# A change to a kernel

A Trainium2 kernel in Tile for eight cores. Each change is traced through the code before it is run; then its result is given, and at the end why.

## The inputs

From the reference program:

~~~python
D_MODEL = 1024
BATCH = 1
SEQ = 1024
DEPTH = 1
DEC_BATCH = 1
DEC_SEQ = 512
PAST_LEN = 128
M_HEADS = 4
M_HEAD_DIM = 256
M_WIDTH = M_HEADS * M_HEAD_DIM
M_CHUNK = 128
M_CONV = 3
A_PATTERNS = ((128, 1), (512, 4), (2048, 16))
N_GROUPS = 3
A_HEADS = 8
A_HEAD_DIM = 64
A_WIDTH = A_HEADS * A_HEAD_DIM
A_QBLOCK = 64
N_BUCKETS = 32
MAX_DISTANCE = 1024
EPS = 1e-6
N_BRANCHES = 2
IN_SPLITS = (2 * M_WIDTH, M_WIDTH, M_WIDTH, M_WIDTH, 2 * M_HEADS, 2 * M_HEADS,
             3 * N_GROUPS * A_WIDTH, A_WIDTH, N_BRANCHES * D_MODEL)
IN_COLS = sum(IN_SPLITS)
kernel_name = "hybrid_mlstm_dilated_attn_encoder"
_drawn_inputs = setup_float32
def setup_float32(seed: int = 0) -> dict:
    key = jax.random.key(0)
    ks = jax.random.split(key, 14)
    f32 = jnp.float32
    nrm = lambda k_, shape: jax.random.normal(k_, shape, f32)
    return {
        "x_prompt": nrm(ks[0], (BATCH, SEQ, D_MODEL)),
        "x_sample": nrm(ks[1], (DEC_BATCH, DEC_SEQ, D_MODEL)),
        "pre_norm_w": 1.0 + 0.1 * nrm(ks[2], (DEPTH, D_MODEL)),
        "w_in": nrm(ks[3], (DEPTH, D_MODEL, IN_COLS)) * D_MODEL ** -0.5,
        "m_conv_w": nrm(ks[4], (DEPTH, M_CONV, 2 * M_WIDTH)) * M_CONV ** -0.5,
        "m_conv_b": 0.01 * nrm(ks[5], (DEPTH, 2 * M_WIDTH)),
        "m_igate_b": 0.1 * nrm(ks[6], (DEPTH, 2, M_HEADS)),
        "m_fgate_b": jnp.linspace(3.0, 6.0, M_HEADS, dtype=f32)[None, None, :] + 0.1 * nrm(ks[7], (DEPTH, 2, M_HEADS)),
        "m_head_norm_w": 1.0 + 0.1 * nrm(ks[8], (DEPTH, M_HEADS, M_HEAD_DIM)),
        "w_proj_m": nrm(ks[9], (DEPTH, M_WIDTH, D_MODEL)) * M_WIDTH ** -0.5,
        "w_proj_a": nrm(ks[10], (DEPTH, A_WIDTH, D_MODEL)) * A_WIDTH ** -0.5,
        "w_out": nrm(ks[11], (DEPTH, D_MODEL, D_MODEL)) * D_MODEL ** -0.5,
        "post_norm_w": 1.0 + 0.1 * nrm(ks[12], (DEPTH, D_MODEL)),
        "rel_bias_table": 0.5 * nrm(ks[13], (N_BUCKETS, N_GROUPS, A_HEADS)),
    }
def setup_float32(seed=0):
    import zlib
    import numpy as np
    out = dict(_drawn_inputs(seed))
    spreads = {}
    factors = {'m_conv_b': 8.0, 'm_igate_b': 42.989}
    for name, (base, spread) in spreads.items():
        noise = np.random.default_rng([zlib.crc32(name.encode()), seed]).standard_normal(out[name].shape)
        drawn = base * np.exp(spread * noise) if base else spread * noise
        out[name] = __import__('jax').numpy.asarray(drawn.astype(out[name].dtype))
    for name, factor in factors.items():
        out[name] = (out[name] * factor).astype(out[name].dtype)
    return out
def setup_inputs():
    return {k: jnp.asarray(v).astype(jnp.bfloat16) for k, v in setup_float32(0).items()}
~~~

## The kernel

This version passes the check below. Parts that the changes do not touch are left out, as marked.

~~~python
import functools
import math
import ml_dtypes
import numpy as np
import concourse.bass as bass
from concourse import mybir
from concourse.kernels.custom_comms.operand import DstId, remote_transfer
from concourse.libnrt import PhysicalAddress, get_dma_mask_from_physical, logical_to_physical_core_id
from concourse.masks import make_identity
F32 = mybir.dt.float32
BF = mybir.dt.bfloat16
AF = mybir.ActivationFunctionType
ALU = mybir.AluOpType
AX = mybir.AxisListType
NEG = -1.0e30
EPS = 1e-6
RG = [list(range(8))]
def input_shard_spec():
    return {}
def _bucket(rel):
    nb, exact, md = 16, 8, 1024
    n = np.abs(rel)
    large = exact + (np.log(np.maximum(n, 1) / exact) / math.log(md / exact) * (nb - exact)).astype(np.int32)
    large = np.minimum(large, nb - 1)
    return (rel > 0).astype(np.int32) * nb + np.where(n < exact, n, large)
BT = [(0, -64, 1, 1), (0, 64, 1, 1), (1, 0, 1, 4), (1, -128, 1, 4), (1, 128, 1, 4), (2, 0, 2, 16), (2, 0, 4, 16)]
def _onehot():
    oh = np.zeros((33, 7 * 256), np.float32)
    for i, (g, shift, sp, dil) in enumerate(BT):
        for u in range(255):
            d = 127 - u + shift
            if d % sp == 0 and abs(d // sp) <= 64:
                oh[int(_bucket(np.array(d // sp * dil))), i * 256 + u] = 1.0
            else:
                oh[32, i * 256 + u] = NEG
    return oh
BQ_TYPES = (0, 1, 2, 4, 3, 2, 5, 6)
@functools.cache
def _pair_plan(slot):
    phys = [logical_to_physical_core_id(lg, slot, trn_type="TRN2") for lg in range(128)]
    out = {}
    for lg, ps in enumerate(phys):
        pd = phys[lg ^ 1]
        out[ps] = (pd, get_dma_mask_from_physical(ps, pd))
    return out
@functools.cache
def _gather_plan(slot):
    phys = [logical_to_physical_core_id(lg, slot, trn_type="TRN2") for lg in range(128)]
    out = {}
    for lg, ps in enumerate(phys):
        first = lg - lg % 8
        masks = [get_dma_mask_from_physical(phys[first + r], phys[first]) for r in range(8)]
        out[ps] = (lg % 8, phys[first], masks[lg % 8], sum(bin(m).count("1") for m in masks))
    return out
def sl(base, n, st):
    return slice(base, base + (n - 1) * st + 1, st)
def kernel(tc, ins, outs):
    nc = tc.nc
    pid = nc.partition_id()
    hd = pid // 2
    xp, xs_, w = ins["x_prompt"], ins["x_sample"], ins["w_in"]
# ... lines 62 to 64 left out
    with es:
        P = es.enter_context(tc.sbuf_pool(name="sb", bufs=1))
        R1 = es.enter_context(tc.sbuf_pool(name="r1", bufs=1))
        R2 = es.enter_context(tc.sbuf_pool(name="r2", bufs=1))
        R3 = es.enter_context(tc.sbuf_pool(name="r3", bufs=1))
        W2 = es.enter_context(tc.sbuf_pool(name="wk", bufs=2))
        PS = es.enter_context(tc.psum_pool(name="ps", bufs=1))
        def psum(tag, shape=(128, 512), dt=F32, bufs=None):
            return PS.tile(list(shape), dt, tag=tag, bufs=bufs, name="ps_" + tag)
        acc = lambda shape=(128, 512), dt=F32: psum("acc", shape, dt, 2)
        gen = lambda shape=(128, 512), dt=F32: psum("gen", shape, dt, 4)
        pop = lambda shape=(128, 512), dt=F32: psum("po", shape, dt, 2)
        hmp = gen
        x3 = [R2.tile([128, 4, 1024], BF, name=f"x3_{g}", offset=8192 * g) for g in range(3)]
        def loadx(g):
            src = (xp[0, 512 * g:512 * g + 512, :] if g < 2 else xs_[0, :, :]).rearrange("(b p) d -> p b d", p=128)
            for b in range(4):
                nc.sync.dma_start(out=x3[g][:, b, :], in_=src[:, b, :])
        loadx(0)
        wvm = P.tile([128, 8, 132], BF, name="wvm", tag="wvm")
        nc.sync.dma_start(out=wvm[:, :, 0:128], in_=wk[:, :, bass.ds(pid * 128 + 2048, 128)])
        wif = P.tile([128, 8, 16], BF, name="wif")
        nc.sync.dma_start(out=wif[:], in_=wk[:, :, 5120:5136])
        loadx(1)
        wqm = R3.tile([128, 8, 2, 128], BF, name="wqm", offset=12320)
# ... lines 90 to 93 left out
        wqkA = P.tile([128, 8, 6, 64], BF, name="wqkA", tag="wqkA")
# ... lines 95 to 97 left out
        wvA = P.tile([128, 8, 4, 64], BF, name="wvA", tag="wvA")
        for i, c0 in enumerate((9744, 5136 + 6 * 512, 5136 + 7 * 512, 5136 + 8 * 512)):
            nc.sync.dma_start(out=wvA[:, :, i, :], in_=wk[:, :, bass.ds(pid * 64 + c0, 64)])
        wgo = P.tile([128, 8, 4, 128], BF, name="wgo", tag="wgo")
        for i, c0 in enumerate((3072, 4096, 10256, 11280)):
            nc.sync.dma_start(out=wgo[:, :, i, :], in_=wk[:, :, bass.ds(pid * 128 + c0, 128)])
        prewb = P.tile([128, 8], BF, name="prewb")
# ... lines 105 to 118 left out
        ident = P.tile([128, 128], BF, name="ident")
        nc.scalar.dma_start(out=ident[:], in_=identd[:, :])
        cstf = P.tile([128, 3, 128], F32, name="cstf")
        nc.scalar.dma_start(out=cstf[:].rearrange("p a b -> p (a b)"), in_=cstd[:, :])
        identf = cstf[:, 2, :]
        Jm = P.tile([128, 4, 128], BF, name="Jm")
        nc.scalar.dma_start(out=Jm[:].rearrange("p a b -> p (a b)"), in_=cb3d[:, :])
        J = Jm[:, 0, :]
        mask = Jm[:, 1:3, :]
        S2 = Jm[:, 3, 0:64]
        nhalf = P.tile([128, 16], F32, name="nhalf")
        nc.gpsimd.memset(nhalf[:], -0.5)
        prew = P.tile([128, 8], F32, name="prew")
        nc.vector.tensor_copy(prew[:], prewb[:])
        qkT = P.tile([65, 6, 1536], BF, name="qkT", tag="qkT")
# ... lines 134 to 136 left out
        xT = R1.tile([128, 8, 1536], BF, name="xT", offset=0)
        ss = P.tile([128, 12], F32, name="ss")
        rst = P.tile([128, 12], F32, name="rst")
        vaug = P.tile([128, 12, 130], BF, name="vaug")
        nc.gpsimd.memset(vaug[:, :, 128:130], 1.0)
        IFt = P.tile([128, 12, 4], F32, name="IFt")
        ones1 = P.tile([1, 128], F32, name="ones1")
        onesc = P.tile([128, 1], F32, name="onesc")
        OFF = (1, 513, 1027)
        pre = R3.tile([128, 2, 1540], BF, name="pre", offset=0)
        c1 = R3.tile([128, 2, 1536], BF, name="c1", offset=6176)
        def proj(wt, g, M=128):
            ps = acc()
            for k in range(8):
                nc.tensor.matmul(ps[0:M, :], lhsT=wt(k), rhs=xT[:, k, g * 512:(g + 1) * 512], start=k == 0, stop=k == 7)
            return ps
        def xnorm(g):
            for h2 in range(2):
                ts = slice(4 * g + 2 * h2, 4 * g + 2 * h2 + 2)
                for b in (2 * h2, 2 * h2 + 1):
                    t = 4 * g + b
                    jk = W2.tile([128, 1024], BF, name="junk", tag="tf", bufs=3)
# ... lines 159 to 176 left out
        def vif(g):
            for t0, n in ((4 * g, 3), (4 * g + 3, 1)):
                ps = acc((128, 3, 132))
                for j in range(n):
                    t = t0 + j
                    for k in range(8):
                        nc.tensor.matmul(ps[:, j, :], lhsT=xT[:, k, t * 128:(t + 1) * 128], rhs=wvm[:, k, :], start=k == 0, stop=k == 7)
                nc.scalar.copy(vaug[:, t0:t0 + n, 0:128], ps[:, 0:n, 0:128])
                nc.vector.tensor_tensor(IFt[:, t0:t0 + n, :], ps[:, 0:n, 128:132], gbb[:].unsqueeze(1).to_broadcast([128, n, 4]), ALU.add)
        def qkm(g):
            for i in range(2):
                ps = proj(lambda k: wqm[:, k, i, :], g)
                nc.vector.tensor_copy(pre[:, i, OFF[g]:OFF[g] + 512], ps[:])
                nc.scalar.activation(c1[:, i, g * 512:(g + 1) * 512], ps[:], AF.Identity, scale=cw[:, i, 1:2], bias=cb[:, i:i + 1])
        xnorm(0)
        gbb = P.tile([128, 4], BF, name="gbb")
        cw = P.tile([128, 2, 3], F32, name="cw")
        cb = P.tile([128, 2], F32, name="cb")
# ... lines 195 to 199 left out
        tab = P.tile([33, 3], BF, name="tab")
        nc.vector.memset(tab[32:33, :], 1.0)
        nc.gpsimd.dma_start(out=tab[0:32, :], in_=ins["rel_bias_table"][:, :, bass.ds(pid, 1)])
        hw = P.tile([128, 1], F32, name="hw")
# ... lines 204 to 206 left out
        ohb = P.tile([33, 1792], BF, name="ohb", tag="ohb")
# ... lines 208 to 221 left out
        qkx = [P.tile([128, 2, 1536], BF, name=f"qkx{i}", tag=f"qkx{i}") for i in range(2)]
        mine, oth = qkx
        for i in (1, 0):
            for s0, n, o in ((0, 1024, 1), (1024, 512, 1027)):
                t0 = W2.tile([128, 1024], BF, name="cv0", tag="tf", bufs=3)
                t2 = W2.tile([128, 1024], BF, name="cv2", tag="tf", bufs=3)
# ... lines 228 to 243 left out
        LI = P.tile([128, 64], F32, name="LI")
        LF = P.tile([128, 64], F32, name="LF")
# ... lines 246 to 249 left out
        ab = P.tile([128, 2, 12], F32, name="ab")
# ... lines 251 to 259 left out
        Bc = P.tile([128, 64], F32, name="Bc")
        nc.vector.tensor_copy(Bc[:], psb[:, 0:64])
        A = P.tile([128, 64], F32, name="A")
# ... lines 263 to 265 left out
        Ar = P.tile([64, 128], F32, name="Ar")
        nc.vector.tensor_copy(Ar[:], psr[:])
        G = P.tile([64, 128], F32, name="G")
        nc.vector.tensor_tensor_scan(G[0:32, :], Ar[0:32, :], Ar[0:32, :], -3e38, ALU.max, ALU.max)
        nc.vector.tensor_tensor_scan(G[32:64, ::-1], Ar[32:64, ::-1], Ar[32:64, ::-1], -3e38, ALU.max, ALU.max)
        Gl = P.tile([64, 1], F32, name="Gl")
# ... lines 272 to 276 left out
        gl = P.tile([1, 2, 64], F32, name="gl")
        nc.vector.tensor_copy(gl[:], psl[0:1, :, :])
        mn = P.tile([1, 64], F32, name="mn")
        mr = P.tile([1, 2, 64], F32, name="mr")
# ... lines 281 to 292 left out
        mb = P.tile([128, 2, 64], F32, name="mb")
        nc.vector.tensor_copy(mb[:].rearrange("p a b -> p (a b)"), psm[:, 0:128])
        mc = P.tile([64, 1], F32, name="mc")
        nc.vector.tensor_copy(mc[:], psm[0:64, 128:129])
        M = P.tile([64, 128], F32, name="M")
        nc.vector.tensor_scalar(M[:], G[:], mc[:], None, ALU.max)
        NW = P.tile([128, 128], BF, name="NW")
# ... lines 300 to 303 left out
        ex = P.tile([128, 4, 64], F32, name="ex")
# ... lines 305 to 312 left out
        A16 = P.tile([128, 64], F32, name="A16")
        nc.vector.tensor_scalar(A16[:], A[:], -LN16, None, ALU.add)
        vu = P.tile([128, 12, 2, 130], BF, name="vu", tag="vu")
# ... lines 316 to 319 left out
        E = R2.tile([128, 12, 2, 128], BF, name="E", offset=9728)
        for g in range(3):
            for d in range(2):
                ps = hmp((128, 4, 128))
                for j in range(4):
                    c = 32 * d + 4 * g + j
                    nc.tensor.matmul(ps[:, j, :], lhsT=S2[:, c:c + 1].to_broadcast([128, 128]), rhs=NW[:], start=True, stop=False)
                    nc.tensor.matmul(ps[:, j, :], lhsT=ident[:], rhs=mask[:, d, :], start=False, stop=True)
                for j in range(4):
                    c = 32 * d + 4 * g + j
                    nc.scalar.activation(E[:, 4 * g + j, d, :], ps[:, j, :], AF.Exp, bias=A16[:, c:c + 1])
        for a in range(3):
            for g in range(3):
                ps = proj(lambda k: wqkA[:, k, 2 * a:2 * a + 2, :].rearrange("p a b -> p (a b)"), g)
                nc.scalar.activation(qT[0:64, a, g * 512:(g + 1) * 512], ps[0:64, :], AF.Copy, scale=0.125)
                nc.vector.tensor_copy(kT[0:64, a, g * 512:(g + 1) * 512], ps[64:128, :])
        frd = nc.dram_tensor("frd", [2048], BF)
        frow = R3.tile([1, 1792], BF, name="frow", offset=0)
        for a, b, g in ((0, 512, 0), (512, 1024, 1), (1024, 1280, 1), (1280, 1792, 2)):
            ps = gen()
            nc.tensor.matmul(ps[0:1, 0:b - a], lhsT=tab[:, g:g + 1], rhs=ohb[:, a:b], start=True, stop=True)
            nc.scalar.copy(frow[:, a:b], ps[0:1, 0:b - a])
        nc.scalar.dma_start(out=frd[0:1792].unsqueeze(0), in_=frow[:])
        Bf = P.tile([128, 7, 128], BF, name="Bf")
        nc.scalar.dma_start(out=Bf[:], in_=bass.AP(tensor=frd, offset=0, ap=[[1, 128], [256, 7], [1, 128]]))
        BQ = P.tile([128, 8, 128], BF, name="BQ", tag="BQ")
        for h4 in range(2):
            ps = gen((128, 4, 128))
            for j in range(4):
                nc.tensor.matmul(ps[:, j, :], lhsT=Bf[:, BQ_TYPES[h4 * 4 + j], :], rhs=J, start=True, stop=True)
            nc.scalar.copy(BQ[:, h4 * 4:h4 * 4 + 4, :], ps[:])
        BQf = BQ[:].rearrange("p a b -> p (a b)")
        mg = P.tile([128, 36], BF, name="mg")
        colinfo = []
        maxq = []
        def maxitem(*a):
            maxq.append((len(colinfo), *a))
            colinfo.append((a[1], a[2], a[0]))
        def domax(col, g, qb, st, kb, n, b0):
            ps = gen((128, 256))
            nc.tensor.matmul(ps[:, 0:n], lhsT=qT[0:64, g, sl(qb, 128, st)], rhs=kT[0:64, g, sl(kb, n, st)], start=True, stop=True)
            jk = W2.tile([128, 256], BF, name="mxj")
            nc.vector.tensor_tensor_reduce(jk[:, 0:n], ps[:, 0:n], BQf[:, b0:b0 + n], 1.0, -3e38, ALU.add, ALU.max, mg[:, col:col + 1])
        for s0, n in ((0, 1024), (1024, 512)):
            nb = n // 128
            for q in range(nb):
                lo, hi = (64 if q == 0 else 0), (192 if q == nb - 1 else 256)
                maxitem(0, s0 + 128 * q, 1, s0 + 128 * q - 64 + lo, hi - lo, lo)
            if n == 1024:
                for r in range(4):
                    for i in range(2):
                        maxitem(1, r + 512 * i, 4, r, 256, 256 if i == 0 else 512)
                for r in range(8):
                    maxitem(2, r, 8, r, 128, 768)
            else:
                for r in range(4):
                    maxitem(1, s0 + r, 4, s0 + r, 128, 256)
                for r in range(4):
                    maxitem(2, s0 + r, 4, s0 + r, 128, 896)
        def maxrows(rg):
            t0 = rg * 512
            prev = None
            for g in range(3):
                ps = gen()
                for c, (base, st, cg) in enumerate(colinfo):
                    if cg != g or (base >= 1024) != (rg == 2):
                        continue
                    last = base + 127 * st
                    if last < t0 or base >= t0 + 512:
                        continue
                    i0 = 0 if base >= t0 else (t0 - base + st - 1) // st
                    i1 = min(128, (t0 + 511 - base) // st + 1)
                    nc.tensor.matmul(ps[0:1, sl(base + i0 * st - t0, i1 - i0, st)], lhsT=mg[:, c:c + 1], rhs=ident[:, i0:i1], start=True, stop=True)
                cur = W2.tile([1, 512], BF, name="mrow", tag="to")
                if prev is None:
                    nc.scalar.copy(cur[:], ps[0:1, :])
                else:
                    nc.vector.tensor_tensor(cur[:], ps[0:1, :], prev[:], ALU.max)
                prev = cur
            nc.vector.tensor_scalar(qT[64:65, :, t0:t0 + 512], prev[:].unsqueeze(1).to_broadcast([1, 3, 512]), -1.0, None, ALU.mult)
        vt = []
        vidx = {}
        def addv(key, base, st, n):
            vidx[key] = len(vt)
            vt.append((key[0], base, st, n))
        for s0, n in ((0, 1024), (1024, 512)):
            for j in range(n // 128 + 1):
                lo = max(0, 128 * j - 64)
                hi = min(n, 128 * j + 64)
                addv((0, s0, j), s0 + lo, 1, hi - lo)
        for r in range(4):
# ... lines 411 to 417 left out
        NV = len(vt)
        V = R2.tile([128, NV, 128], BF, name="V", offset=0)
        nc.gpsimd.memset(V[:, :, 64:128], 2.0)
        azs = P.tile([64, 1536], BF, name="azs", tag="azs")
        v0T = R3.tile([64, 1536], BF, name="v0T", offset=6176)
        def azv(g):
            cs = slice(g * 512, (g + 1) * 512)
            ps = proj(lambda k: wvA[:, k, 0:2, :].rearrange("p a b -> p (a b)"), g)
            nc.scalar.copy(v0T[:, cs], ps[64:128, :])
            ta = W2.tile([64, 512], BF, name="ta", tag="ta")
            nc.scalar.activation(ta[:], ps[0:64, :], AF.Tanh, scale=0.5)
            nc.vector.scalar_tensor_tensor(azs[:, cs], ta[:], 1.0, ps[0:64, :], ALU.add, ALU.mult)
        g0full = [i for i in range(NV) if vt[i][0] == 0 and vt[i][3] == 128]
        g0half = [i for i in range(NV) if vt[i][0] == 0 and vt[i][3] == 64]
        def vevac(ids, rows, ps):
            j = 0
            while j < len(ids):
                e = j + 1
                while e < len(ids) and ids[e] == ids[e - 1] + 1:
                    e += 1
                nc.vector.tensor_copy(V[0:rows, ids[j]:ids[e - 1] + 1, 0:64], ps[0:rows, j:e, :])
                j = e
        def g0v():
            for ids, rows in ((g0full, 128), (g0half, 64)):
                ps = gen((128, 16, 64), BF)
                for j, i in enumerate(ids):
                    nc.tensor.transpose(ps[0:rows, j, :], v0T[:, sl(vt[i][1], rows, 1)], ident[0:64, 0:64])
                vevac(ids, rows, ps)
        rest = [i for i in range(NV) if vt[i][0] > 0]
        def vrest(a):
            ids = rest[a:a + 8]
            ps = acc((128, 8, 64))
            for j, i in enumerate(ids):
                g, base, st, n = vt[i]
                for k in range(8):
                    nc.tensor.matmul(ps[:, j, :], lhsT=xT[:, k, sl(base, n, st)], rhs=wvA[:, k, 1 + g, :], start=k == 0, stop=k == 7)
            vevac(ids, 128, ps)
        qc = lambda kk, cs: qkx[kk][:, 0, cs]
        kc = lambda kk, cs: qkx[kk][:, 1, cs]
        kt = R2.tile([128, 12, 2, 128], BF, name="kt", offset=9728 + 6144)
        for c2 in range(6):
# ... lines 459 to 464 left out
        Pm = P.tile([128, 12, 2, 128], BF, name="Pm")
        for c4 in range(3):
# ... lines 467 to 472 left out
            sc = W2.tile([128, 4, 128], BF, name="sc", tag="to")
# ... lines 474 to 476 left out
        hsum = P.tile([128, 12, 128], F32, name="hsum")
        hss = [P.tile([128, n], F32, name=f"hss{n}") for n in (8, 4)]
        written = set()
        C32, Cb = {}, {}
        def step(cpair, first, last):
            nm = W2.tile([128, 2, 130], F32, name="nm")
            for d, c in enumerate(cpair):
                col = 32 * d + c
                cs = slice(c * 128, (c + 1) * 128)
                ps = hmp((128, 2, 130))
                nc.tensor.matmul(ps[:, 0, :], lhsT=Pm[:, c, d, :], rhs=vaug[:, c, :], start=True, stop=True)
                if first:
                    nc.scalar.copy(nm[:, d, :], ps[:, 0, :])
                else:
                    for j in range(2):
                        nc.tensor.matmul(ps[:, 1, :], lhsT=qc(j, cs), rhs=Cb[d][:, j, :], start=j == 0, stop=j == 1)
                    wc = W2.tile([128, 130], F32, name="wc")
                    nc.scalar.activation(wc[:], ps[:, 1, :], AF.Copy, scale=ex[:, 3, col:col + 1])
                    nc.vector.tensor_tensor(nm[:, d, :], ps[:, 0, :], wc[:], ALU.add)
                if not last:
                    pc = hmp((128, 2, 130))
                    for j in range(2):
                        nc.tensor.matmul(pc[:, j, :], lhsT=kt[:, c, j, :], rhs=vu[:, c, d, :], start=True, stop=True)
                    cn = W2.tile([128, 2, 130], F32, name=f"C{d}")
                    cbn = W2.tile([128, 2, 130], BF, name=f"Cb{d}")
                    if first:
                        nc.vector.tensor_copy(cn[:], pc[:])
                    else:
                        nc.vector.scalar_tensor_tensor(cn[:], C32[d][:], ex[:, 1, col:col + 1], pc[:], ALU.mult, ALU.add)
                    nc.scalar.copy(cbn[:], cn[:])
                    C32[d], Cb[d] = cn, cbn
            f_, b_ = cpair
            thr = ex[:, 2, sl(f_, 2, 32 + b_ - f_)]
            rd = W2.tile([128, 2], F32, name="rd")
            nc.vector.scalar_tensor_tensor(rd[:], nm[:, :, 128], -1.0, thr, ALU.mult, ALU.max)
            nc.vector.tensor_tensor(rd[:], nm[:, :, 128], rd[:], ALU.max)
            nc.vector.reciprocal(rd[:], rd[:])
            for d, c in enumerate(cpair):
                if c not in written:
                    nc.vector.tensor_scalar(hsum[:, c, :], nm[:, d, 0:128], rd[:, d:d + 1], None, ALU.mult)
                    written.add(c)
                else:
                    nc.vector.scalar_tensor_tensor(hsum[:, c, :], nm[:, d, 0:128], rd[:, d:d + 1], hsum[:, c, :], ALU.mult, ALU.add)
                    jk = W2.tile([128, 128], BF, name="hjunk")
                    nc.scalar.activation(jk[:], hsum[:, c, :], AF.Square, accum_out=hss[c // 8][:, c % 8:c % 8 + 1])
        steps = [((c0 + s_, c0 + n - 1 - s_), s_ == 0, s_ == n - 1) for c0, n in ((0, 8), (8, 4)) for s_ in range(n)]
        GT = [P.tile([128, 8, 2, 128], BF, name="GTp"), P.tile([128, 8, 2, 64], BF, name="GTs")]
        YA = P.tile([64, 8, 192], BF, name="YA", tag="YA")
        def slotview(t, g):
            return t[:, 4 * g:4 * g + 4, 0:128] if g < 2 else t[:, :, 128:192]
        def pv_(ap, g):
            return ap.rearrange("p (a b) -> p a b", a=4 if g < 2 else 8)
        po = {}
        kq = []
        def kmajor(*a):
            kq.append((dokm, a))
        def dokm(batch, rows, bts):
            nb_ = len(batch)
            ps = gen((128, 4, 128))
            for i, (g, kb, kst, vi, qb, qs) in enumerate(batch):
                nc.tensor.matmul(ps[0:rows, i, :], lhsT=kT[0:65, g, sl(kb, rows, kst)], rhs=qT[0:65, g, sl(qb, 128, qs)], start=True, stop=False)
                bt, j0 = bts[i]
                nc.tensor.matmul(ps[0:rows, i, :], lhsT=J[:, j0:j0 + rows], rhs=Bf[:, bt, :], start=False, stop=True)
            pt = W2.tile([128, 4, 128], BF, name="pt", bufs=3)
            nc.scalar.activation(pt[0:rows, 0:nb_, :], ps[0:rows, 0:nb_, :], AF.Exp)
            for i, (g, kb, kst, vi, qb, qs) in enumerate(batch):
                for i0, i1 in ([(0, 64), (64, 128)] if qs == 8 else [(0, 128)]):
                    t = qb + i0 * qs
                    rg = t // 512
                    nc.tensor.matmul(po[rg][:, sl(t - rg * 512, i1 - i0, qs)], lhsT=V[0:rows, vi, :], rhs=pt[0:rows, i, i0:i1],
                                     start=rg in startset, stop=False, skip_group_check=True)
                    startset.discard(rg)
        startset = set()
        def openpo(rgs):
            for rg in rgs:
                po[rg] = pop()
                startset.add(rg)
        def closepo(rgs):
            for g in rgs:
                row = W2.tile([1, 512], F32, name="drow", tag="tf", bufs=3)
                nc.scalar.copy(row[:], po[g][64:65, :])
                psd = gen((128, 4))
                for q_ in range(4):
                    nc.tensor.matmul(psd[:, q_:q_ + 1], lhsT=row[:, q_ * 128:(q_ + 1) * 128], rhs=ones1[:, 0:1], start=True, stop=True)
                rdc = W2.tile([128, 4], F32, name="rdc")
                rdh = W2.tile([128, 2, 4], BF, name="rdh")
# ... lines 563 to 565 left out
                psr_ = gen()
                for q_ in range(4):
                    for h2 in range(2):
                        nc.tensor.matmul(psr_[0:64, q_ * 128:(q_ + 1) * 128], lhsT=rdh[:, h2, q_:q_ + 1].to_broadcast([128, 64]), rhs=ident[:], start=h2 == 0, stop=h2 == 1)
                azr = W2.tile([64, 512], BF, name="azr", tag="ta")
                nc.vector.tensor_tensor(azr[:], psr_[0:64, :], azs[:, g * 512:(g + 1) * 512], ALU.mult)
                nc.vector.tensor_tensor(slotview(YA, g), pv_(po[g][0:64, :], g), pv_(azr[:], g), ALU.mult)
        for s0, n in ((0, 1024), (1024, 512)):
            nb = n // 128
            rgs = [0, 1] if n == 1024 else [2]
            kq.append((openpo, (rgs,)))
            for a in range(0, nb - 1, 4):
                bl = [(0, s0 + 128 * q + 64, 1, vidx[(0, s0, q + 1)], s0 + 128 * q, 1) for q in range(a, min(a + 4, nb - 1))]
                kmajor(bl, 128, [(1, 0)] * len(bl))
            ql = nb - 1
            kmajor([(0, s0 + n - 64, 1, vidx[(0, s0, nb)], s0 + 128 * ql, 1), (0, s0, 1, vidx[(0, s0, 0)], s0, 1)], 64, [(1, 0), (0, 64)])
            for a in range(1, nb, 4):
                bl = [(0, s0 + 128 * q - 64, 1, vidx[(0, s0, q)], s0 + 128 * q, 1) for q in range(a, min(a + 4, nb))]
                kmajor(bl, 128, [(0, 0)] * len(bl))
            if n == 1024:
                for r in range(4):
                    bl, bt = [], []
                    for i in range(2):
                        for j in range(2):
                            bl.append((1, r + 512 * j, 4, vidx[(1, 0, r, j)], r + 512 * i, 4))
                            bt.append((2 + (0 if i == j else (1 if j < i else 2)), 0))
                    kmajor(bl, 128, bt)
                for r0 in (0, 4):
                    kmajor([(2, r, 8, vidx[(2, 0, r)], r, 8) for r in range(r0, r0 + 4)], 128, [(5, 0)] * 4)
            else:
                kmajor([(1, s0 + r, 4, vidx[(1, s0, r, 0)], s0 + r, 4) for r in range(4)], 128, [(2, 0)] * 4)
                kmajor([(2, s0 + r, 4, vidx[(2, s0, r)], s0 + r, 4) for r in range(4)], 128, [(6, 0)] * 4)
            kq.append((closepo, (rgs,)))
        def exch(dst, src, pat, rep):
            with tc.collective(replica_groups=RG, shared_outs=[dst], sems=1) as cc:
                (rv,) = cc.sems
                inc = cc.remote_dma_broadcast_einops(dst, src, remote_sem=rv, **{("repeat" if rep else "rearrange"): pat})
                cc.wait_inc(rv, inc, acquire=[dst])
        oz = P.tile([128, 1536], BF, name="oz", tag="ohb")
        YM = [P.tile([128, 8, 128], BF, name="YMp", tag="wvm"), P.tile([128, 8, 64], BF, name="YMs")]
        def ozu(g):
            cs = slice(g * 512, (g + 1) * 512)
            ps = proj(lambda k: wgo[:, k, 0, :], g)
            to = W2.tile([128, 512], BF, name="to")
            nc.scalar.activation(to[:], ps[:], AF.Tanh, scale=0.5)
            nc.vector.tensor_scalar(to[:], to[:], 1.0, hw[:], ALU.add, ALU.mult)
            ps = proj(lambda k: wgo[:, k, 1, :], g)
            tz = W2.tile([128, 512], BF, name="tz")
            nc.scalar.activation(tz[:], ps[:], AF.Tanh, scale=0.5)
            nc.vector.scalar_tensor_tensor(tz[:], tz[:], 1.0, ps[:], ALU.add, ALU.mult)
            nc.vector.tensor_tensor(oz[:, cs], to[:], tz[:], ALU.mult)
        YMv = lambda g: YM[0][:, 4 * g:4 * g + 4, :] if g < 2 else YM[1][:]
        def hnorm(g):
            cs = slice(g * 512, (g + 1) * 512)
            ps = gen((128, 4, 128), BF)
            for j in range(4):
                c = 4 * g + j
                hn = W2.tile([128, 128], BF, name="hn")
                nc.vector.tensor_scalar(hn[:], hsum[:, c, :], hrs[:, c:c + 1], None, ALU.mult)
                nc.tensor.transpose(ps[:, j, :], hn[:], ident[:])
            nc.vector.tensor_tensor(YMv(g), pv_(ps[:].rearrange("p a b -> p (a b)"), g), pv_(oz[:, cs], g), ALU.mult)
        fill = [lambda g=g: azv(g) for g in range(3)] + [g0v] + [lambda a=a: vrest(a) for a in range(0, len(rest), 8)]
        nfill = len(fill)
        for i, it in enumerate(maxq):
            domax(*it)
            if i % 5 == 4 and fill:
                fill.pop(0)()
            if i == 23:
                maxrows(0)
                maxrows(1)
        while fill:
            fill.pop(0)()
        maxrows(2)
        GR = [P.tile([128, 8, 2, 128], BF, name="GRp"), P.tile([128, 8, 2, 64], BF, name="GRs", tag="BQ")]
        wpa = P.tile([128, 4, 1024], BF, name="wpa", tag="wqkA")
        nc.sync.dma_start(out=wpa[:], in_=ins["w_proj_a"][0, :, :].rearrange("(r p) d -> p r d", p=128))
        wpm = R3.tile([128, 8, 1024], BF, name="wpm", offset=0)
        nc.sync.dma_start(out=wpm[:], in_=ins["w_proj_m"][0, :, :].rearrange("(r p) d -> p r d", p=128))
        fin = P.tile([128, 3, 1024], BF, name="fin", tag="vu")
        xo, xo2, pw = fin[:, 0, :], fin[0:64, 1, :], fin[:, 2, :]
        nc.sync.dma_start(out=xo, in_=xp[0, bass.ds(pid * 128, 128), :])
        nc.sync.dma_start(out=xo2, in_=xs_[0, bass.ds(pid * 64, 64), :])
        nc.sync.dma_start(out=pw, in_=ins["post_norm_w"][0, :].partition_broadcast(128))
        def gates(g):
            t = GT[0] if g < 2 else GT[1]
            for i in range(2):
                ps = proj(lambda k: wgo[:, k, 2 + i, :], g)
                dst = t[:, 4 * g:4 * g + 4, i, :] if g < 2 else t[:, :, i, :]
                nc.scalar.activation(dst, pv_(ps[:], g), AF.Tanh, scale=0.5)
        mg2 = [P.tile([128, 8, n], BF, name=f"mg2_{n}", tag="azs" if n == 128 else "ohm") for n in (128, 64)]
        def pa(pi, t0, n):
            per = 512 // n
            for j0 in range(0, 8, per):
                ps = acc((128, per, n))
                for j in range(j0, j0 + per):
                    for r in range(4):
                        nc.tensor.matmul(ps[:, j - j0, :], lhsT=wpa[:, r, j * 128:(j + 1) * 128], rhs=YAr[:, 2 * r, t0:t0 + n], start=r == 0, stop=r == 3)
                nc.vector.scalar_tensor_tensor(mg2[pi][:, j0:j0 + per, :], GR[pi][:, j0:j0 + per, 1, :], 1.0, ps[:], ALU.add, ALU.mult)
        def pm(pi, n):
            per = 512 // n
            for j0 in range(0, 8, per):
                ps = acc((128, per, n))
                for j in range(j0, j0 + per):
                    for r in range(8):
                        nc.tensor.matmul(ps[:, j - j0, :], lhsT=wpm[:, r, j * 128:(j + 1) * 128], rhs=YMr[pi][:, r, :], start=r == 0, stop=r == 7)
                tm = W2.tile([128, per, n], BF, name="tm", tag="tz")
                nc.vector.scalar_tensor_tensor(tm[:], GR[pi][:, j0:j0 + per, 0, :], 1.0, ps[:], ALU.add, ALU.mult)
                nc.vector.tensor_tensor(mg2[pi][:, j0:j0 + per, :], mg2[pi][:, j0:j0 + per, :], tm[:], ALU.add)
        def wout(pi, n, xr, yt):
            pss = []
            fs = W2.tile([128, 2], F32, name="fs")
            for hf in range(2):
                ps = pop()
                for j in range(8):
                    nc.tensor.matmul(ps[0:n, :], lhsT=mg2[pi][:, j, :], rhs=wo[:, j, hf * 512:(hf + 1) * 512], start=j == 0, stop=j == 7)
                jk = W2.tile([128, 512], BF, name="fjunk", tag="ta")
                nc.scalar.activation(jk[0:n, :], ps[0:n, :], AF.Square, accum_out=fs[0:n, hf:hf + 1])
                pss.append(ps)
            rs = W2.tile([128, 1], F32, name="frs")
            nc.vector.tensor_tensor(rs[0:n, :], fs[0:n, 0:1], fs[0:n, 1:2], ALU.add)
            nc.vector.tensor_scalar(rs[0:n, :], rs[0:n, :], 1.0 / 1024, 4 * EPS, ALU.mult, ALU.add)
            nc.gpsimd.tensor_tensor(rs[0:n, :], rs[0:n, :], nhalf[0:n, 0:1], ALU.pow)
            t0_ = W2.tile([128, 512], BF, name="tf0", tag="to")
            t1_ = W2.tile([128, 512], BF, name="tf1", tag="to")
            nc.scalar.activation(t0_[0:n, :], pss[0][0:n, :], AF.Copy, scale=rs[0:n, :])
            nc.vector.scalar_tensor_tensor(t1_[0:n, :], pss[1][0:n, :], rs[0:n, :], pw[0:n, 512:1024], ALU.mult, ALU.mult)
            nc.vector.tensor_tensor(yt[:, 512:1024], t1_[0:n, :], xr[:, 512:1024], ALU.add)
            nc.vector.tensor_tensor(t0_[0:n, :], t0_[0:n, :], pw[0:n, 0:512], ALU.mult)
            nc.vector.tensor_tensor(yt[:, 0:512], t0_[0:n, :], xr[:, 0:512], ALU.add)
        yo = P.tile([128, 1024], BF, name="yo", tag="qkx1")
        yo2 = P.tile([64, 1024], BF, name="yo2", tag="qkx0")
        ya = R2.tile([128, 8, 1024], BF, name="ya", offset=6144)
        ya2 = P.tile([128, 4, 1024], BF, name="ya2", tag="wgo")
        def gather0(dst, src, slot):
            same = _gather_plan(0) == _gather_plan(1)
            with tc.collective(replica_groups=RG, shared_outs=[dst], sems=2) as cc:
                passed = cc.remote_sem_update_broadcast(cc.sems[1]).ins
                for arm in tc.SwitchCoreId([mybir.EngineType.Pool], n=128 if same else 512):
                    rank, pd, em, tot = _gather_plan(arm.node_id_4 & 1)[arm.pa.phys]
                    pa_ = PhysicalAddress.from_phys(pd)
                    cc.remote_dma_fused([remote_transfer(dst_ids=[DstId(rid=pa_.rid, pnc=pa_.pnc)], dma_engine_mask=em,
                                                         remote_sem=cc.sems[0].sem, src=src, dst=slot(dst, rank))])
                    if rank == 0:
                        cc.wait_inc(cc.sems[0], tot, acquire=[dst])
                cc.wait_inc(cc.sems[1], passed.remote_sem_inc(), acquire=[dst])
        hsa = [P.tile([128, 8, n], F32, name=f"hsa{n}") for n in (8, 4)]
        hrs = P.tile([128, 12], F32, name="hrs")
        YAr = P.tile([128, 8, 192], BF, name="YAr")
        YMr = [P.tile([128, 8, n], BF, name=f"YMr{n}", tag=f"YMr{n}") for n in (128, 64)]
        gx = lambda pi: exch(GR[pi][:].rearrange("p s a b -> p s (a b)"), GT[pi][:].rearrange("p s a b -> p s (a b)"), "R p S f -> S p R f", False)
        ymx = lambda pi: exch(YMr[pi][:], YM[pi][:], "R p S f -> S p R f", False)
        def hsx(pi):
            cs = slice(0, 8) if pi == 0 else slice(8, 12)
            exch(hsa[pi][:], hss[pi][:], "R p f -> S p R f", True)
            nc.vector.tensor_reduce(hrs[:, cs], hsa[pi][:, bass.ds(hd * 2, 2), :].rearrange("p a c -> p c a"), AX.X, ALU.add)
            nc.gpsimd.tensor_scalar(hrs[:, cs], hrs[:, cs], 16.0 / 256, 16 * EPS, ALU.mult, ALU.add)
            nc.gpsimd.tensor_tensor(hrs[:, cs], hrs[:, cs], nhalf[:, 0:8 if pi == 0 else 4], ALU.pow)
        def yax():
            exch(YAr[0:64, :, :], YA[:], "R p S f -> S p R f", False)
            nc.vector.tensor_copy(YAr[64:128, 0:8:2, :], YAr[0:64, 1:8:2, :])
        def loadwo():
            nc.sync.dma_start(out=wo[:], in_=ins["w_out"][0, :, :].rearrange("(r p) d -> p r d", p=128))
        def store(q_, eng, dst, src):
            for arm in tc.SwitchCoreId([eng], n=128 if _gather_plan(0) == _gather_plan(1) else 512):
                if arm.logical % 8 == 0:
                    q_.dma_start(out=dst, in_=src)
        wo = R1.tile([128, 8, 1024], BF, name="wo", offset=0)
        after = {0: [lambda: ozu(0), lambda: gates(0)], 1: [lambda: ozu(1), lambda: gates(1)], 2: [lambda: gx(0), lambda: ozu(2)],
                 3: [lambda: gates(2), loadwo, lambda: gx(1)], 7: [lambda: hsx(0)], 8: [yax]}
        ki = 0
        for i in range(12):
            step(*steps[i])
            k1_ = min(len(kq), max(0, (i - 1)) * len(kq) // 7)
            for f_, a_ in kq[ki:k1_]:
                f_(*a_)
            ki = k1_
            for f_ in after.get(i, ()):
                f_()
        hsx(1)
        pa(0, 0, 128)
        hnorm(0)
        hnorm(1)
        ymx(0)
        pa(1, 128, 64)
        hnorm(2)
        ymx(1)
        pm(0, 128)
        wout(0, 128, xo, yo)
        pm(1, 64)
        gather0(ya[:], yo[:], lambda t, r_: t[:, r_, :])
        store(nc.sync, mybir.EngineType.SP, outs[0][0, :, :].rearrange("(r p) f -> p r f", p=128), ya[:])
        wout(1, 64, xo2, yo2)
        gather0(ya2[:], yo2[:], lambda t, r_: t[64 * (r_ // 4):64 * (r_ // 4) + 64, r_ % 4, :])
        for h2 in range(2):
            store(nc.sync, mybir.EngineType.SP, outs[1][0, 256 * h2:256 * h2 + 256, :].rearrange("(r p) f -> p r f", p=64), ya2[64 * h2:64 * h2 + 64, :, :])
~~~

## The check

Each version is built for the chip and then run in the instruction-level simulator with its race detector on. The run must end, and the outputs must be finite and agree with the reference within bounds. A version can fail by a data race, a semaphore race, a deadlock, NaN or inf, wrong values, a read of memory that it has not written, or a refusal by the build. The simulator fills memory that was never written with NaN and refuses most reads of bytes that still belong to an earlier tile. Tile gives a tile its slot at its first write; tiles of one tag take their slots in the order in which the code first writes them, while other ready work may be reordered; a deadlock over slots is found when the kernel is built.

## Change 1, to the kernel above

~~~diff
--- before.py
+++ after.py
@@ -521,9 +521,8 @@
                     nc.scalar.activation(jk[:], hsum[:, c, :], AF.Square, accum_out=hss[c // 8][:, c % 8:c % 8 + 1])
         steps = [((c0 + s_, c0 + n - 1 - s_), s_ == 0, s_ == n - 1) for c0, n in ((0, 8), (8, 4)) for s_ in range(n)]
         GT = [P.tile([128, 8, 2, 128], BF, name="GTp"), P.tile([128, 8, 2, 64], BF, name="GTs")]
-        YA = P.tile([64, 8, 192], BF, name="YA", tag="YA")
-        def slotview(t, g):
-            return t[:, 4 * g:4 * g + 4, 0:128] if g < 2 else t[:, :, 128:192]
+        YA = [P.tile([64, 8, 128], BF, name="YAp"), P.tile([64, 8, 64], BF, name="YAs")]
+        YAv = lambda g: YA[0][:, 4 * g:4 * g + 4, :] if g < 2 else YA[1][:]
         def pv_(ap, g):
             return ap.rearrange("p (a b) -> p a b", a=4 if g < 2 else 8)
         po = {}
@@ -569,7 +568,7 @@
                         nc.tensor.matmul(psr_[0:64, q_ * 128:(q_ + 1) * 128], lhsT=rdh[:, h2, q_:q_ + 1].to_broadcast([128, 64]), rhs=ident[:], start=h2 == 0, stop=h2 == 1)
                 azr = W2.tile([64, 512], BF, name="azr", tag="ta")
                 nc.vector.tensor_tensor(azr[:], psr_[0:64, :], azs[:, g * 512:(g + 1) * 512], ALU.mult)
-                nc.vector.tensor_tensor(slotview(YA, g), pv_(po[g][0:64, :], g), pv_(azr[:], g), ALU.mult)
+                nc.vector.tensor_tensor(YAv(g), pv_(po[g][0:64, :], g), pv_(azr[:], g), ALU.mult)
         for s0, n in ((0, 1024), (1024, 512)):
             nb = n // 128
             rgs = [0, 1] if n == 1024 else [2]
@@ -624,18 +623,6 @@
                 nc.vector.tensor_scalar(hn[:], hsum[:, c, :], hrs[:, c:c + 1], None, ALU.mult)
                 nc.tensor.transpose(ps[:, j, :], hn[:], ident[:])
             nc.vector.tensor_tensor(YMv(g), pv_(ps[:].rearrange("p a b -> p (a b)"), g), pv_(oz[:, cs], g), ALU.mult)
-        fill = [lambda g=g: azv(g) for g in range(3)] + [g0v] + [lambda a=a: vrest(a) for a in range(0, len(rest), 8)]
-        nfill = len(fill)
-        for i, it in enumerate(maxq):
-            domax(*it)
-            if i % 5 == 4 and fill:
-                fill.pop(0)()
-            if i == 23:
-                maxrows(0)
-                maxrows(1)
-        while fill:
-            fill.pop(0)()
-        maxrows(2)
         GR = [P.tile([128, 8, 2, 128], BF, name="GRp"), P.tile([128, 8, 2, 64], BF, name="GRs", tag="BQ")]
         wpa = P.tile([128, 4, 1024], BF, name="wpa", tag="wqkA")
         nc.sync.dma_start(out=wpa[:], in_=ins["w_proj_a"][0, :, :].rearrange("(r p) d -> p r d", p=128))
@@ -653,24 +640,23 @@
                 dst = t[:, 4 * g:4 * g + 4, i, :] if g < 2 else t[:, :, i, :]
                 nc.scalar.activation(dst, pv_(ps[:], g), AF.Tanh, scale=0.5)
         mg2 = [P.tile([128, 8, n], BF, name=f"mg2_{n}", tag="azs" if n == 128 else "ohm") for n in (128, 64)]
-        def pa(pi, t0, n):
+        def part(pi, n, i, acc_):
+            w_, nr, src, st = ((wpm, 8, YMr, 1), (wpa, 4, YAr, 2))[i]
             per = 512 // n
             for j0 in range(0, 8, per):
                 ps = acc((128, per, n))
                 for j in range(j0, j0 + per):
-                    for r in range(4):
-                        nc.tensor.matmul(ps[:, j - j0, :], lhsT=wpa[:, r, j * 128:(j + 1) * 128], rhs=YAr[:, 2 * r, t0:t0 + n], start=r == 0, stop=r == 3)
-                nc.vector.scalar_tensor_tensor(mg2[pi][:, j0:j0 + per, :], GR[pi][:, j0:j0 + per, 1, :], 1.0, ps[:], ALU.add, ALU.mult)
-        def pm(pi, n):
-            per = 512 // n
-            for j0 in range(0, 8, per):
-                ps = acc((128, per, n))
-                for j in range(j0, j0 + per):
-                    for r in range(8):
-                        nc.tensor.matmul(ps[:, j - j0, :], lhsT=wpm[:, r, j * 128:(j + 1) * 128], rhs=YMr[pi][:, r, :], start=r == 0, stop=r == 7)
-                tm = W2.tile([128, per, n], BF, name="tm", tag="tz")
-                nc.vector.scalar_tensor_tensor(tm[:], GR[pi][:, j0:j0 + per, 0, :], 1.0, ps[:], ALU.add, ALU.mult)
-                nc.vector.tensor_tensor(mg2[pi][:, j0:j0 + per, :], mg2[pi][:, j0:j0 + per, :], tm[:], ALU.add)
+                    for r in range(nr):
+                        nc.tensor.matmul(ps[:, j - j0, :], lhsT=w_[:, r, j * 128:(j + 1) * 128], rhs=src[pi][:, st * r, :], start=r == 0, stop=r == nr - 1)
+                g_, m_ = GR[pi][:, j0:j0 + per, i, :], mg2[pi][:, j0:j0 + per, :]
+                if not acc_:
+                    nc.vector.scalar_tensor_tensor(m_, g_, 1.0, ps[:], ALU.add, ALU.mult)
+                else:
+                    tm = W2.tile([128, per, n], BF, name="tm", tag="tz")
+                    nc.vector.scalar_tensor_tensor(tm[:], g_, 1.0, ps[:], ALU.add, ALU.mult)
+                    nc.vector.tensor_tensor(m_, m_, tm[:], ALU.add)
+        pm = lambda pi, n: part(pi, n, 0, False)
+        pa = lambda pi, n: part(pi, n, 1, True)
         def wout(pi, n, xr, yt):
             pss = []
             fs = W2.tile([128, 2], F32, name="fs")
@@ -710,7 +696,7 @@
                 cc.wait_inc(cc.sems[1], passed.remote_sem_inc(), acquire=[dst])
         hsa = [P.tile([128, 8, n], F32, name=f"hsa{n}") for n in (8, 4)]
         hrs = P.tile([128, 12], F32, name="hrs")
-        YAr = P.tile([128, 8, 192], BF, name="YAr")
+        YAr = [P.tile([128, 8, n], BF, name=f"YAr{n}") for n in (128, 64)]
         YMr = [P.tile([128, 8, n], BF, name=f"YMr{n}", tag=f"YMr{n}") for n in (128, 64)]
         gx = lambda pi: exch(GR[pi][:].rearrange("p s a b -> p s (a b)"), GT[pi][:].rearrange("p s a b -> p s (a b)"), "R p S f -> S p R f", False)
         ymx = lambda pi: exch(YMr[pi][:], YM[pi][:], "R p S f -> S p R f", False)
@@ -720,9 +706,9 @@
             nc.vector.tensor_reduce(hrs[:, cs], hsa[pi][:, bass.ds(hd * 2, 2), :].rearrange("p a c -> p c a"), AX.X, ALU.add)
             nc.gpsimd.tensor_scalar(hrs[:, cs], hrs[:, cs], 16.0 / 256, 16 * EPS, ALU.mult, ALU.add)
             nc.gpsimd.tensor_tensor(hrs[:, cs], hrs[:, cs], nhalf[:, 0:8 if pi == 0 else 4], ALU.pow)
-        def yax():
-            exch(YAr[0:64, :, :], YA[:], "R p S f -> S p R f", False)
-            nc.vector.tensor_copy(YAr[64:128, 0:8:2, :], YAr[0:64, 1:8:2, :])
+        def yax(pi):
+            exch(YAr[pi][0:64, :, :], YA[pi][:], "R p S f -> S p R f", False)
+            nc.vector.tensor_copy(YAr[pi][64:128, 0:8:2, :], YAr[pi][0:64, 1:8:2, :])
         def loadwo():
             nc.sync.dma_start(out=wo[:], in_=ins["w_out"][0, :, :].rearrange("(r p) d -> p r d", p=128))
         def store(q_, eng, dst, src):
@@ -730,28 +716,35 @@
                 if arm.logical % 8 == 0:
                     q_.dma_start(out=dst, in_=src)
         wo = R1.tile([128, 8, 1024], BF, name="wo", offset=0)
-        after = {0: [lambda: ozu(0), lambda: gates(0)], 1: [lambda: ozu(1), lambda: gates(1)], 2: [lambda: gx(0), lambda: ozu(2)],
-                 3: [lambda: gates(2), loadwo, lambda: gx(1)], 7: [lambda: hsx(0)], 8: [yax]}
-        ki = 0
+        fill = [lambda g=g: azv(g) for g in range(3)] + [g0v] + [lambda a=a: vrest(a) for a in range(0, len(rest), 8)]
         for i in range(12):
             step(*steps[i])
-            k1_ = min(len(kq), max(0, (i - 1)) * len(kq) // 7)
-            for f_, a_ in kq[ki:k1_]:
-                f_(*a_)
-            ki = k1_
-            for f_ in after.get(i, ()):
-                f_()
+            for it in maxq[3 * i:3 * i + 3]:
+                domax(*it)
+            if fill and i < 11:
+                fill.pop(0)()
+            if i == 7:
+                hsx(0)
+                maxrows(0)
+                maxrows(1)
+        while fill:
+            fill.pop(0)()
         hsx(1)
-        pa(0, 0, 128)
-        hnorm(0)
-        hnorm(1)
-        ymx(0)
-        pa(1, 128, 64)
-        hnorm(2)
-        ymx(1)
-        pm(0, 128)
+        maxrows(2)
+        ozu(0)
+        ozu(1)
+        nprompt = [i for i, e in enumerate(kq) if e[0] is closepo][0] + 1
+        mid = {2: [lambda: hnorm(0), lambda: hnorm(1), lambda: ymx(0)], 4: [lambda: gates(0)], 6: [lambda: gates(1), lambda: gx(0)], 8: [lambda: ozu(2)],
+               nprompt - 1: [lambda: hnorm(2), lambda: yax(0), lambda: ymx(1)],
+               nprompt + 1: [lambda: gates(2), lambda: gx(1), loadwo], nprompt + 3: [lambda: pm(0, 128)], len(kq) - 1: [lambda: yax(1)]}
+        for i, (f_, a_) in enumerate(kq):
+            f_(*a_)
+            for h_ in mid.get(i, ()):
+                h_()
+        pa(0, 128)
+        pm(1, 64)
         wout(0, 128, xo, yo)
-        pm(1, 64)
+        pa(1, 64)
         gather0(ya[:], yo[:], lambda t, r_: t[:, r_, :])
         store(nc.sync, mybir.EngineType.SP, outs[0][0, :, :].rearrange("(r p) f -> p r f", p=128), ya[:])
         wout(1, 64, xo2, yo2)
~~~

### Trace

1. The diff in order.
 - YA (one `[64,8,192]` tile) becomes YAp `[64,8,128]` and YAs `[64,8,64]`. `slotview` becomes `YAv`, and closepo's last write uses it.
 - The fill/domax/maxrows loop is removed from its place before the loads of wpa, wpm and fin.
 - `pa` and `pm` merge into `part`. `pm` now writes mg2 first and `pa` accumulates.
 - YAr becomes two tiles, and `yax` takes `pi`.
 - The step loop now carries domax, fill, hsx(0) and maxrows. The kq loop follows it, with `mid` hooks for ozu, gates, hnorm, the exchanges, loadwo and pm(0). The tail is reordered.

2. YA split. For g=0 and g=1 closepo writes `YA[0][:, 4*g:4*g+4, :]`, shape [64,4,128]; `pv_` gives [64,4,128]. For g=2 it writes `YA[1][:]`, [64,8,64], and `pv_` with a=8 gives [64,8,64]. The bytes per partition are 2048+1024, equal to the old 3072. YAr is 2048+1024 against 3072. Shapes and space agree.

3. `part`. For i=0 the table gives wpm, 8 rows, YMr, stride 1; for i=1 it gives wpa, 4 rows, YAr, stride 2.
 - The pa read `src[pi][:, 2*r, :]` takes slots 0, 2, 4, 6 on 128 partitions. Partitions 0-63 come from the exchange; partitions 64-127 of slots 0, 2, 4, 6 come from `YAr[pi][0:64, 1:8:2, :]`. All are written.
 - `GR[...][:, :, i, :]` keeps index 0 for the mLSTM and 1 for attention, as gates writes them.
 - For n=128, per=4: one acc tile is 4*128*4 = 2048 bytes, one bank. For n=64, per=8 gives the same. Each accumulation group ends before the next starts in its bank, so `start` clears no open partial sum; the Trainium skill's PSUM page makes that the condition.

4. Counts in the step loop.
 - maxq: the prompt gives 8+8+8 = 24 and the sample 4+4+4 = 12, so 36 in all. `maxq[3*i:3*i+3]` over 12 steps covers 0..35.
 - At i=7, items 0..23 are done, which are all the prompt columns that maxrows(0) and maxrows(1) read. maxrows(2) comes after item 35.
 - fill has 3+1+ceil(24/8) = 7 entries, popped at i=0..6. azv runs at 0, 1, 2, g0v at 3 and vrest at 4, 5, 6. All of V is written before kq starts.

5. Head norms. Prompt pairs are (0,7), (1,6), ..., (7,0), so second visits to chunks fall at steps 4..7 and `hss[0]` is full after step 7, when hsx(0) runs. hsx(1) follows step 11. hnorm(0), hnorm(1) and hnorm(2) come later, and ozu(0), ozu(1) and ozu(2) precede their hnorm. Closed.

6. kq positions. The prompt part has 1 open, 2+1+2 group-0 batches, 4, 2 and 1 close, 13 entries, so nprompt=13. The sample part has 1+1+1+1+1+1+1 = 7 entries. len(kq)=20, so the mid keys are 2, 4, 6, 8, 12, 14, 16 and 19, all distinct. yax(0) follows closepo at 12, and yax(1) follows closepo at 19. gx(0) comes after gates(0) and gates(1). Each exchange has its source written.

7. wo on xT (both R1, offset 0). loadwo is at 14, after gates(2), the last xT reader; vrest, azv and ozu are all earlier in the code. Closed by that order.

8. Tags.
 - GRs on `BQ`: first written by gx(1), after every domax has read BQf.
 - oz on `ohb`: after frow's matmuls.
 - fin on `vu`: its loads come before the steps in the code, and the steps still read vu. The loads must be held until the last non-final step; no step reads fin, so no loop arises.
 - The tile on `ohm` is not judged.

9. mg2[0] on `azs`. pm(0) at 16 now makes the first write to mg2[0]. azs is read by closepo for g=2 at 19: `azs[:, g * 512:(g + 1) * 512]`. Does this block? pm(0)'s two acc tiles (j0=0 and 4) fill both acc slots and wait. Between 16 and 19, dokm and closepo use gen and po, not acc. So mg2[0] waits for closepo([2]) alone, and closepo does not need acc. By itself this is a delay, but the edge stands: pm(0) completes only after closepo([2]).

10. R3 placement after the removed loop.
 - wpm is at offset 0 and takes 8*1024*2 = 16384 bytes. v0T is at offset 6176 and takes 1536*2 = 3072 bytes, up to 9248. They overlap fully on partitions 0-63.
 - Before the change, azv wrote v0T and g0v read it ahead of `nc.sync.dma_start(out=wpm[:], ...)`.
 - After the change the wpm load keeps its place, but azv(0) is called in step trip 0, azv(2) in trip 2 and g0v in trip 3, all later in the code.
 - So wpm's first write now precedes v0T's first write, while wpm's readers, pm(0) and pm(1), come much later.

11. Does any line close it? `v0T = R3.tile(...)` is called earlier, but a slot is given at the first write, not at the call. If wpm takes the bytes first, then:
 - v0T's first write needs wpm released, that is, pm(0,128) and pm(1,64) finished;
 - pm(0) writes mg2[0], which needs azs released, that is, closepo([2]) finished (step 9);
 - closepo([2]) reads po[2], whose matmuls use `V[0:rows, vi, :]` of group 0;
 - those V entries come from g0v, which reads v0T.

 The circle is v0T → wpm → pm(0) → azs → closepo → V → v0T. azv(0) also writes azs, but that does not break it.

12. Can v0T get the bytes first? wpm also overlaps frow, c1 and wqm, so its load waits for frow's store, and frow's gen tiles follow the E tiles. azv needs only xT, wvA, an acc slot and c1 released, so a scheduler that fills idle TensorE time might place azv(0) ahead of wpm, and the circle would vanish. The two tiles have different tags, so the one-tag order does not decide. In code order wpm is far earlier, and under that order the circle holds.

13. Collectives. hsx, ymx, gx and yax each have their own semaphore scope and the same code order on every core. The tail reads YMr[1] and YAr[1] after their waits. No fault is found there.

14. Weighing. The arithmetic, shapes, counts and exchanges agree. The one serious fault is wpm and v0T sharing R3 bytes with their first writes now in the opposite order, joined to mg2[0] on azs. It is met at the build as a slot cycle, unless the scheduler places azv early. The forecast is a deadlock, with a real chance of passing.

Verdict before the run: it deadlocks (chance of passing: 33 in 100).

### Result

The version deadlocked.

~~~text
concourse.bass_interp.DeadlockException: Deadlock detected!
Tile wo_1154 (needed by I-2467, InstDMACopy from kernel.py::713) is waiting for a slot of tag 'offset=0 bytes=16384 bufs=1 align_bytes=32' of pool 'r1' (bufs=1); live tiles on the bytes of that tag's free slots: xT_172.
Tile fin_1137 (needed by I-1138, InstDMACopy from kernel.py::633) is waiting for a slot of tag 'vu' of pool 'sb' (bufs=1); all of that tag's slots are held by vu_811.
Tile v0T_1043 (needed by I-1203, InstTensorCopy from kernel.py::426) is waiting for a slot of tag 'offset=6176 bytes=3072 bufs=1 align_bytes=32' of pool 'r3' (bufs=1); live tiles on the bytes of that tag's free slots: wpm_1135.
Tile ps_acc_1314 (needed by I-1315, InstMatmult from kernel.py::151) is waiting for a slot of tag 'acc' of pool 'ps' (bufs=2); all of that tag's slots are held by ps_acc_1194, ps_acc_1254.
If the tiles on a line above must be live at the same time, raise bufs= for their tag or give some of them another tag.
If tiles on the same bytes must be live at the same time, give one of them other bytes, for example with offset= or a larger ring window.
Core 0, ins I-1139, InstDMACopy from kernel.py::634 deadlocked waiting for instruction I-1138, InstDMACopy from kernel.py::633 to start in instruction I-1139
Core 0, ins I-1205, InstActivation from kernel.py::428 deadlocked waiting for instruction I-1203, InstTensorCopy from kernel.py::426 to start in instruction I-1205
Core 0, ins I-1206, InstTensorScalarPtr from kernel.py::429 deadlocked waiting for instruction I-1203, InstTensorCopy from kernel.py::426 to complete in instruction I-1206
Core 0, ins I-1206, InstTensorScalarPtr from kernel.py::429 deadlocked waiting for instruction I-1205, InstActivation from kernel.py::428 to complete in instruction I-1206
Core 0, ins I-1265, InstActivation from kernel.py::428 deadlocked waiting for instruction I-1263, InstTensorCopy from kernel.py::426 to start in instruction I-1265
[cut]
~~~

## Trying a fix

Steps 10 and 11 found it: the message has `v0T_1043`, needed by I-1203, held off by `wpm_1135` on `r3` bytes at 6176. `ps_acc_1314` waits behind the stalled `azv` tiles. The repair must put `wpm`'s load after `g0v`. The message is cut.

~~~diff
--- before.py
+++ after.py
@@ -628,5 +628,4 @@
         nc.sync.dma_start(out=wpa[:], in_=ins["w_proj_a"][0, :, :].rearrange("(r p) d -> p r d", p=128))
         wpm = R3.tile([128, 8, 1024], BF, name="wpm", offset=0)
-        nc.sync.dma_start(out=wpm[:], in_=ins["w_proj_m"][0, :, :].rearrange("(r p) d -> p r d", p=128))
         fin = P.tile([128, 3, 1024], BF, name="fin", tag="vu")
         xo, xo2, pw = fin[:, 0, :], fin[0:64, 1, :], fin[:, 2, :]
@@ -730,4 +729,5 @@
         while fill:
             fill.pop(0)()
+        nc.sync.dma_start(out=wpm[:], in_=ins["w_proj_m"][0, :, :].rearrange("(r p) d -> p r d", p=128))
         hsx(1)
         maxrows(2)
~~~

With the load after the `fill` loop, `v0T` is written and read before `wpm` takes its bytes, and `pm(0, 128)` still follows the load. No space is added. `mg2[0]` must still wait for `closepo` of group 2, but nothing between them needs an `acc` tile. `fin` waits only for the steps' last read of `vu`. A second fault in the moved collectives or on tag `ohm` remains possible, but a pass is more likely. Chance of passing: 82 in 100.

The patched version passed the check.

The run confirms that the moved `wpm` load lets the kernel build and pass the check; the patched version was not run on a chip. It does not test `azs` or tag `ohm` alone. The patch cures the fault for the check by ordering the load after `g0v`, and adds no wait elsewhere. It gives up the load's place above the steps. The `mid` table, before `pm(0, 128)`, is another place for it. The repair did not have to move the load, as the try said: other bytes for `v0T`, which the message also offers, would part the two tiles if `r3` has room for them.

## Why change 1 failed

Tiles placed by offset that overlap keep their first writes in program order, each waiting for the last use of the tiles written earlier on its bytes. Change 1 moved the calls of `azv` and `g0v` below the `wpm` load, so `v0T` had to wait for the last `pm`. Before the change, the fill loop stood above that load and protected the bytes.

At least two circles close behind that wait. The one in step 11 runs through `azs` and V. A shorter one runs through tag `acc`: the tiles of `pm` are first written after those of `azv`, and an `azv` tile cannot be released until its rows are copied into `v0T`.

The waits of `fin` and `wo` are likely consequences. `g0v` writes its `gen` tile before the later steps write theirs, so it holds back the steps that still read `vu`, and `wo` needs every reader of xT to finish.

On a chip. The build stops while the instructions are being ordered, so no program exists and nothing reaches a chip.

The trace in hindsight. Steps 10 and 11 decided it, and both hold. The 36 `maxq` items, the 13 and 7 `kq` entries and the `mid` keys agree with the code on recount. The 7 fill entries rest on 24 V entries of groups 1 and 2, appended in left-out lines, but the `vidx` keys used support that count.

Step 12 left room for `azv(0)` to go ahead of the load because the tags differ. The program order of overlapping tiles placed by offset leaves none, so the chance that step 14 kept open on that ground was not there.

Step 9 looked at `acc` only between positions 16 and 19 and so missed the shorter circle. It was right that `mg2[0]` on `azs` is by itself a delay: the patched version keeps it and passed. Step 8 was also right about `fin` on `vu`, which does wait in the message but closes no loop of its own.

To carry over. When a change reverses the first writes of two tiles whose fixed-offset bytes overlap, take the new program order of first writes as binding and follow what the last readers of the tile now written first need, PSUM slots of a shared tag included.
